# A change to a kernel

A Trainium2 kernel in raw Bass. Each change is traced through the code before it is run; then its result is given, and at the end why.

## The inputs

From the reference program:

~~~python
D_MODEL = 1024
BATCH = 1
SEQ = 512
DEPTH = 1
CHUNK = 64
Q_BLOCK = 128
ROPE_THETA = 500000.0
EPS = 1e-6
NEG = -1e30
MLA_HEADS = 8
MLA_Q_LORA = 384
MLA_KV_LORA = 256
MLA_NOPE = 64
MLA_ROPE = 32
MLA_V = 64
DSA_HEADS = 8
DSA_HEAD_DIM = 64
DSA_ROT = DSA_HEAD_DIM // 4
IDX_HEADS = 8
IDX_DIM = 64
IDX_ROT = IDX_DIM // 4
DSA_TOPK_MAX = 256
N_GROUPS = 8
EXPERTS_PER_GROUP = 4
N_EXPERTS = N_GROUPS * EXPERTS_PER_GROUP
EXPERT_FF = 256
TOPK_IN_GROUP = 2
IN_SIZES = (
    MLA_Q_LORA,
    MLA_KV_LORA,
    MLA_ROPE,
    DSA_HEADS * DSA_HEAD_DIM,
    DSA_HEADS * DSA_HEAD_DIM,
    DSA_HEADS * DSA_HEAD_DIM,
    IDX_HEADS * IDX_DIM,
    IDX_DIM,
    IDX_HEADS,
    D_MODEL,
    D_MODEL,
)
IN_WIDTH = sum(IN_SIZES)
N_META = 16
CONV_WIDTH = D_MODEL
CONV_KERNEL = 31
RWKV_HEAD = 64
RWKV_HEADS = D_MODEL // RWKV_HEAD
RWKV_WIDTH = RWKV_HEADS * RWKV_HEAD
DECAY_LORA = 64
ICLR_LORA = 64
GATE_LORA = 160
D_FF = 2816
FFN_KERNEL = 3
ALPHA = (2.0 * DEPTH) ** 0.25
def setup_inputs(seed=0):
    out = dict(first_inputs(seed))
    for name, value in second_inputs(seed + 1).items():
        if name != "x":
            out[name + "_2"] = value
    return out
def setup_inputs(seed=0):
    import zlib
    import numpy as np
    out = dict(_drawn_inputs(seed))
    spreads = {}
    factors = {'mla_q_norm_g': 2.944, 'b_router_group': 2.857, 'b_router_expert': 3.609}
    for name, (base, spread) in spreads.items():
        noise = np.random.default_rng([zlib.crc32(name.encode()), seed]).standard_normal(out[name].shape)
        drawn = base * np.exp(spread * noise) if base else spread * noise
        out[name] = __import__('jax').numpy.asarray(drawn.astype(out[name].dtype))
    for name, factor in factors.items():
        out[name] = (out[name] * factor).astype(out[name].dtype)
    return out
~~~

## The kernel

This version passes the check below. Parts that the changes do not touch are left out, as marked.

~~~python
from contextlib import ExitStack
import numpy as np
import concourse.bass as bass
from concourse import mybir
F32 = mybir.dt.float32
F32R = mybir.dt.float32r
ALU = mybir.AluOpType
ACT = mybir.ActivationFunctionType
AX = mybir.AxisListType.X
P = 128
D = 1024
KD = D // P
T1 = 512
META = 16
T2 = T1 + META
RING = 4
# ... lines 17 to 32 left out
SLAB_COUNTS = [
# ... lines 34 to 38 left out
    ("g_up", 2), ("gate_b", 8), ("rw_out", 8), ("w_o2", 8), ("ffn_up", 2 * NF), ("ffn_down", NF),
]
SLAB0, _n = {}, 0
for _name, _c in SLAB_COUNTS:
    SLAB0[_name] = _n
# ... lines 44 to 49 left out
    ("norm_mix_g", 8), ("mla_q_norm_g", 3), ("mla_kv_norm_g", 2), ("norm_ffn_g", 8), ("final_norm_g", 8),
    ("ln_in_g", 8), ("ln_in_b", 8), ("b_gate", 16), ("conv_dw", 8 * TAPS), ("conv_dw_b", 8),
    ("conv_ln_g", 8), ("conv_ln_b", 8), ("mu", 27), ("w0", 8), ("a0", 8), ("k_k", 8), ("k_a", 8),
    ("r_k", 8), ("lnx_g", 8), ("lnx_b", 8), ("ln1_g", 8), ("ln1_b", 8), ("ffn_dw", 3 * 2 * NF),
    ("ln2_g", 8), ("ln2_b", 8), ("router", 8 * 40), ("w_i", 64), ("meta", 8 * META),
]
PCOL, _n = {}, 0
for _name, _c in PARAM_COLS:
    PCOL[_name] = _n
    _n += _c
N_PARAMS = _n
CONST0 = [("ident", P), ("mean1024", P), ("ones64", P), ("mean64", P), ("eps", 4)]
# ... lines 62 to 68 stand in the diff
        out[name] = n
        n += c
    return out, n
C0, N0 = offsets(CONST0)
C1, N1 = offsets(CONST1)
C2, N2 = offsets(CONST2)
EPS_RMS, EPS_LN, EPS_GN = 0, 1, 2
def shape_constants():
    f = np.float32
    eye = np.eye(P, dtype=f)
    blk = np.kron(np.eye(2, dtype=f), np.ones((64, 64), f))
    c0 = np.zeros((P, N0), f)
    c0[:, C0["ident"]:][:, :P] = eye
    c0[:, C0["mean1024"]:][:, :P] = 1.0 / D
    c0[:, C0["ones64"]:][:, :P] = blk
    c0[:, C0["mean64"]:][:, :P] = blk / 64
    c0[:, C0["eps"]:][:, :4] = np.array([1e-6, 1e-5, 64e-5, 0], f)
    c1 = np.zeros((P, N1), f)
    c1[:, C1["mean384"]:][:, :P] = f(1.0 / QL)
    c1[:, C1["mean256"]:][:, :P] = f(1.0 / KVL)
    def rotation(starts, rot):
        half = rot // 2
        m, cos, sin = np.zeros((P, P), f), np.ones((P, T1), f), np.zeros((P, T1), f)
        inv = (f(500000.0) ** (-np.arange(half, dtype=f) * f(2.0) / f(rot))).astype(f)
        ang = (np.arange(T1, dtype=f)[:, None] * inv[None, :]).astype(f)
        for s in starts:
            for i in range(half):
                m[s + i + half, s + i] = -1.0
                m[s + i, s + i + half] = 1.0
                for r in (s + i, s + i + half):
                    cos[r], sin[r] = np.cos(ang[:, i]), np.sin(ang[:, i])
# ... lines 100 to 104 left out
        c1[:, C1["sin" + name]:][:, :T1] = sin
    c1[0:64, C1["causal"] + T1 - 64:C1["causal"] + T1] = NEG
    c1[:, C1["rev8"]:][:, :8] = np.arange(8, 0, -1)
    c1[:, C1["rev32"]:][:, :32] = np.arange(32, 0, -1)
    c1[:, C1["before"]:][:, :P] = np.arange(P)[:, None] < np.arange(P)[None, :]
    c1[:, C1["ones"]:][:, :P] = 1.0
    c1[:, C1["iota"]:][:, :P] = np.arange(P)
    c2 = np.zeros((P, N2), f)
    s, t = np.arange(P)[:, None], np.arange(P)[None, :]
    for l in range(6):
        b = 1 << l
        c2[:, C2["levels"] + l * P:][:, :P] = (s // (2 * b) == t // (2 * b)) & (s // b % 2 == 0) & (t // b % 2 == 1)
# ... lines 117 to 122 stand in the diff
    k, n = w.shape
    kt, nt = -(-k // P), -(-n // width)
    full = np.zeros((kt * P, nt, P), w.dtype)
    padded = np.zeros((kt * P, nt * width), w.dtype)
    padded[:k, :n] = w
    full[:, :, :width] = padded.reshape(kt * P, nt, width)
    b = full.reshape(kt, P, nt, P).transpose(2, 0, 1, 3).reshape(nt * kt, P, P)
    pad = -b.shape[0] % 8
    if pad:
        b = np.concatenate([b, np.zeros((pad, P, P), w.dtype)])
    return b.reshape(-1, 8, P, P).transpose(0, 2, 1, 3).reshape(-1, P, 8 * P)
def rows512(w):
    pad = -w.shape[0] % 256
    w = np.concatenate([w, np.zeros((pad, w.shape[1]), w.dtype)]) if pad else w
    return w.reshape(-1, 2, P, 512).transpose(0, 2, 1, 3).reshape(-1, P, 1024)
def lay_out(a):
    w_in, w2 = a["w_in"][0], a["w_in_2"][0]
    o = np.cumsum([0, QL, KVL, ROPE_D, 512, 512, 512, 512, HD, HEADS, D, D])
    part = [w_in[:, o[i]:o[i + 1]] for i in range(11)]
    c = 2 * D
    s = {"c_q": blocks(part[0]), "c_kv": blocks(part[1]),
         "k_r": blocks(w_in[:, o[2] - 64:o[3]], width=96),
         "q_b": blocks(part[3]), "k_b": blocks(part[4]), "v_b": rows512(part[5]),
         "q_i": blocks(part[6]), "k_i": blocks(np.concatenate([part[7], part[7]], 1)),
# ... lines 147 to 157 left out
         "wa_up": np.concatenate([a["w_decay_up_2"][0], a["a_up_2"][0]])[None],
# ... lines 159 to 192 left out
    c0, c1, c2 = shape_constants()
# ... lines 194 to 199 left out
def halves(t):
    return [(0, t)] if t <= 512 else [(0, t // 2), (t // 2, t)]
def fold(ap, t):
    return ap.rearrange("p (h w) -> p h w", h=len(halves(t)))
def program(nc, x_t, slabs, moe_slabs, params_d, router_bias, const0, const1, const2, out):
    top = ExitStack()
    with top:
        count = [0]
        def sem(name):
            count[0] += 1
            return top.enter_context(nc.semaphore(name))
        def sbt(ctx, name, shape, dt=F32):
            return ctx.enter_context(nc.sbuf_tensor(name, shape, dt))
# ... lines 213 to 216 left out
        acc = [top.enter_context(nc.psum_tensor(f"acc{j}", [P, 2, 512], F32)) for j in range(4)]
        ring = [sbt(top, f"ring{j}", [P, 1024]) for j in range(RING)]
        par = sbt(top, "par", [P, N_PARAMS])
        c0 = sbt(top, "c0", [P, N0])
        slab_in = [sem(f"slab_in{j}") for j in range(RING)]
        slab_used = sem("slab_used")
        chains = {e: [sem(f"{e}_chain"), 0] for e in ("dve", "act", "pool")}
        def link(e, eng, ins):
            c = chains[e]
            c[1] += 1
            ins.then_inc(c[0], 1)
            eng.wait_ge(c[0], c[1])
        def k0(name, n=P, at=0):
            return c0[:, C0[name] + at:C0[name] + at + n]
        def pcol(name, k, rows=P):
            return par[0:rows, PCOL[name] + k:PCOL[name] + k + 1]
        def A(j, t, rows=P, r0=0):
            n = len(halves(t))
            return acc[j][r0:r0 + rows, 0:n, 0:t // n]
# ... lines 236 to 241 left out
        def load_slabs(sp, name=None):
# ... lines 243 to 247 left out
            for n in range(issued[0], stop):
                if n - RING in split_rank:
                    sp.wait_ge(lo_made, split_rank[n - RING] + 1)
                elif n >= RING:
                    sp.wait_ge(*freed_by[n - RING])
                sp.dma_start(ring[n % RING][:, :], slabs[n]).then_inc(slab_in[n % RING], 16)
            issued[0] = stop
        def slab_wait(pe, n):
            pe.wait_ge(slab_in[n % RING], 16 * (n // RING + 1))
# ... lines 257 to 266 left out
        class Weights:
# ... lines 268 to 272 left out
            def act(self, act, n):
# ... lines 274 to 278 left out
                slab_wait(act, n)
                if n - self.depth >= self.first:
                    act.wait_ge(*freed_by[n - self.depth])
                nc.scalar.activation(self.hi[n % self.depth][:, :], ring[n % RING][:, :], ACT.Copy).then_inc(hi_made, 1)
            def pool(self, pool, n):
                pool.wait_ge(hi_made, split_rank[n] + 1)
                nc.gpsimd.tensor_tensor(self.lo[n % self.depth][:, :], ring[n % RING][:, :],
                                        self.hi[n % self.depth][:, :].bitcast(F32), ALU.subtract).then_inc(lo_made, 1)
# ... lines 287 to 305 left out
        class Operand:
# ... lines 307 to 312 left out
            def act(self, act, first=0, end=None):
                for k in range(first, end or self.kt):
                    nc.scalar.activation(self.hi[:, k, :], self.x(k), ACT.Copy).then_inc(x_hi, 1)
            def dve(self, dve):
                for k in range(self.kt):
                    dve.wait_ge(x_hi, self.base + k + 1)
                    nc.vector.tensor_tensor(self.lo[:, k, :], self.x(k), self.hi[:, k, :].bitcast(F32),
                                            ALU.subtract).then_inc(x_lo, 1)
# ... lines 321 to 334 left out
        def pe_tiles(pe, w, name, kt, nt, x, t, ready, freed, rows=P, first=0, slots=4):
            n_blocks = nt * kt
            for i in range(nt):
# ... lines 338 to 340 left out
                for k in range(kt):
                    b = i * kt + k
                    n, at = SLAB0[name] + b // 8, b % 8 * P
                    if w is None:
                        if b % 8 == 0:
                            slab_wait(pe, n)
                        pairs = [(ring[n % RING], x(k))]
                    else:
                        if b % 8 == 0:
                            hi, lo = w.wait(pe, n)
# ... lines 351 to 365 left out
        norm_sems = [sem("norm_" + n) for n in ("summed", "centred", "squared", "sq_used", "rooted", "scaled")]
        norm_base = [0] * len(norm_sems)
        def normalize(tag, src, dst, kt, t, mean, gain, bias=None, eps=EPS_RMS, func=None):
            centre = bias is not None
            summed, centred, squared, sq_used, rooted, scaled = norm_sems
            b_ = {id(s): norm_base[i] for i, s in enumerate(norm_sems)}
            for i, n in enumerate((1, kt, kt, kt, 1, kt)):
                norm_base[i] += n if centre or norm_sems[i] not in (summed, centred, scaled) else 0
            wait = lambda eng, s, n: eng.wait_ge(s, b_[id(s)] + n)
            with ExitStack() as ctx:
                sq = [sbt(ctx, f"{tag}_sq{i}", [P, t]) for i in range(4)]
                std = sbt(ctx, tag + "_std", [P, t])
                rstd = sbt(ctx, tag + "_rstd", [P, t])
                with block() as b:
                    @b.tensor
                    def _(pe):
# ... lines 382 to 387 left out
                        for k in range(kt):
                            wait(pe, squared, k + 1)
# ... lines 390 to 394 left out
                    def _(act):
                        for k in range(kt):
                            if centre:
                                wait(act, centred, k + 1)
                            if k >= 4:
                                wait(act, sq_used, k - 3)
                            nc.scalar.activation(sq[k % 4][:, :], (dst if centre else src)(k),
                                                 ACT.Square).then_inc(squared, 1)
                        wait(act, sq_used, kt)
                        nc.scalar.activation(fold(std[:, :], t), A(1, t), ACT.Sqrt,
                                             bias=k0("eps", 1, eps)).then_inc(rooted, 1)
                        if centre:
                            for k in range(kt):
                                wait(act, scaled, k + 1)
                                nc.scalar.activation(dst(k), dst(k), func or ACT.Identity, scale=gain(k),
                                                     bias=bias(k))
                    @b.vector
                    def _(dve):
                        if centre:
                            wait(dve, summed, 1)
                            for k in range(kt):
                                nc.vector.tensor_tensor(fold(dst(k), t), fold(src(k), t), A(0, t),
                                                        ALU.subtract).then_inc(centred, 1)
# ... lines 418 to 457 left out
        def attention_part(att, xt, h, k1):
# ... lines 459 to 474 left out
            with ExitStack() as px, block() as b:
# ... lines 476 to 479 left out
                def _(pe):
                    i = 0
                    for name, n in SLAB_COUNTS[:9]:
                        pe_tiles(pe, w, name, KD, n, hx, T1, tile_ready, tile_out,
                                 rows=96 if name == "k_r" else P, first=i)
                        i += n
                    pe.wait_ge(tile_out, i)
                    for k in range(KD):
                        n = SLAB0["v_b"] + k // 2
                        if k % 2 == 0:
                            hi, lo = w.wait(pe, n)
# ... lines 491 to 504 left out
                def _(act):
                    w.begin(act, ["c_q"], hx)
                    def take(i):
                        name, d, f = dests[i]
                        act.wait_ge(tile_ready, i + 1)
                        rows = 96 if name == "k_r" else P
# ... lines 511 to 534 left out
            with block() as b:
# ... lines 536 to 550 left out
                def _(act):
                    for i in range(16):
                        act.wait_ge(up_ready, i + 1)
                        d, rows = (qa, 96) if i < 8 else (ka, 64)
# ... lines 555 to 565 left out
            with ExitStack() as rx, block() as b:
                prod = [sbt(rx, f"rope_prod{i}", [P, T1]) for i in range(2)]
                @b.tensor
                def _(pe):
                    for i, (x, kind) in enumerate(rope_tiles):
                        rows = 96 if kind else P
# ... lines 572 to 577 left out
                def _(dve):
                    for i, (x, kind) in enumerate(rope_tiles):
                        rows = 96 if kind else P
# ... lines 581 to 589 left out
                def _(pool):
                    for i, (x, kind) in enumerate(rope_tiles):
                        rows = 96 if kind else P
# ... lines 593 to 601 left out
            with ExitStack() as ix, block() as b:
# ... lines 603 to 623 left out
                def _(dve):
                    for u, (qt, hd) in enumerate(units):
# ... lines 626 to 630 left out
                        else:
                            dve.wait_ge(rel_used, u)
                            ins = nc.vector.scalar_tensor_tensor(out=s[:, :], in0=rel[u % 4][:, 0:nk], scalar=w,
# ... lines 634 to 711 left out
        def attend(tag, q, key, v, bias, scale, o):
            s_ready, s_out, probs, scaled, pt_ready, pt_out, o_ready, o_out = attend_sems
# ... lines 714 to 810 left out
        def route(h, k1, h_hi, h_lo, comb, rank, passes):
            logits_ready, biased, hot_made, ranked = sem("rt_logits"), sem("rt_biased"), sem("rt_hot"), sem("rt_ranked")
            shifted, exped, paired, exped2 = sem("rt_shifted"), sem("rt_exped"), sem("rt_paired"), sem("rt_exped2")
            turned, rounded, parted = sem("rt_turned"), sem("rt_rounded"), sem("rt_parted")
            with ExitStack() as rx, block() as b:
# ... lines 816 to 847 left out
                            nc.tensor.matmul(acc[0][:, 0, 8 * tok:8 * tok + 8], k1("before" if t == tok else "ones"),
                                             hot[:, t, :], start=(t == 0), stop=(t == tok))
# ... lines 850 to 853 left out
                def _(dve):
# ... lines 855 to 867 left out
                    def first_best(x, top, n, rev, tmp, best, signal=None):
# ... lines 869 to 872 left out
                        ins = v.tensor_tensor(best, tmp, bc(9, n), ALU.is_equal)
# ... lines 874 to 922 left out
        def experts(mx, xt, h, k1):
# ... lines 924 to 936 left out
            scattered, added, moved_on = sem("scattered"), sem("moe_added"), sem("moved_on")
            bank = lambda i: acc[i // 2][:, i % 2, :]
            SCAT = [2, 3, 7]
            with ExitStack() as ex, block() as b:
# ... lines 941 to 981 left out
                def _(pe):
# ... lines 983 to 997 left out
                            mm = nc.tensor.transpose(bank(7)[:, t * P:(t + 1) * P], gm[:, t, :].bitcast(F32), k0("ident"))
                        mm.then_inc(onehot_t, 1)
                    def body(n, g):
# ... lines 1001 to 1003 left out
                        def gate_up(e):
                            if e >= 2:
                                pe.wait_ge(hid_made, n * 4 + e - 1)
                            for i in range(4):
                                hi, lo = slab(number["gate_up", e, i])
# ... lines 1009 to 1021 left out
                                mm = nc.tensor.transpose(bank(4)[:, f * P:(f + 1) * P], hid[e % 2][:, f * P:(f + 1) * P], k0("ident"))
                            mm.then_inc(hid_turned, 1)
                        def down(e):
# ... lines 1025 to 1027 left out
                            for f in range(2):
                                hi, lo = slab(number["down", e, f])
# ... lines 1030 to 1113 left out
                def _(dve):
                    tt = nc.vector.tensor_tensor
# ... lines 1116 to 1119 left out
                    def slots(n):
                        for i in range(2):
                            dve.wait_ge(g_hi, n * 2 + i + 1)
                            at = slice(512 * i, 512 * i + 512)
                            tt(hg[1][:, at], bank(5 + i), hg[0][:, at].bitcast(F32), ALU.subtract).then_inc(g_lo, 1)
                    def body(n, g):
# ... lines 1126 to 1137 left out
                        def turn(e):
                            dve.wait_ge(hid_hi, n * 4 + e + 1)
                            tt(hidt[e % 2][1][:, :], bank(4)[:, 0:FF], hidt[e % 2][0][:, :].bitcast(F32),
                               ALU.subtract).then_inc(hid_lo, 1)
# ... lines 1142 to 1158 left out
                        for i in range(2):
                            dve.wait_ge(y_hi, n * 2 + i + 1)
                            at = slice(512 * i, 512 * i + 512)
                            tt(ys[1][:, at], bank(2 + i), ys[0][:, at].bitcast(F32), ALU.subtract).then_inc(y_lo, 1)
                        slots(n + 1)
                        for k in range(KD):
                            dve.wait_ge(scattered, n * KD + k + 1)
                            tt(xt[:, k, :], xt[:, k, :], bank(SCAT[k % 3]), ALU.add).then_inc(added, 1)
                        rests(22, 24)
                    def next_pass(ps):
# ... lines 1169 to 1171 left out
                        nc.vector.tensor_scalar(rank[:, :, :], rank[:, :, :], -float(P), None, ALU.add).then_inc(moved_on, 1)
# ... lines 1173 to 1178 left out
        def second_block(h):
            with ExitStack() as sx:
                c2 = sbt(sx, "c2", [P, N2])
                def k2(name, n=P, at=0):
                    return c2[:, C2[name] + at:C2[name] + at + n]
                ht = lambda k: h[:, k, :]
                const2_in, meta_in = sem("const2_in"), sem("meta_in")
                with block() as b:
                    @b.sync
                    def _(sp):
                        sp.dma_start(c2[:, :], const2).then_inc(const2_in, 16)
# ... lines 1190 to 1199 left out
        def mixers(rx, h, k2):
            spilled = sem("spilled")
            wa, xg = sbt(rx, "wa", [P, T2]), sbt(rx, "xg", [P, 2, T2])
            r, k, v = (sbt(rx, n, [P, KD, T2]) for n in ("rw_r", "rw_k", "rw_v"))
            with ExitStack() as cx:
# ... lines 1205 to 1210 left out
                with ExitStack() as gx, block() as b:
# ... lines 1212 to 1229 left out
                    def _(dve):
                        hx.dve(dve)
                        nc.vector.memset(cp[:, :, 0:TAPS - 1], 0.0)
                        for i in range(8):
                            dve.wait_ge(glu_sig, i + 1)
                            nc.vector.tensor_tensor(fold(cp[:, i, TAPS - 1:], T2), fold(sg[i % 2][:, :], T2),
                                                    A(2 * i % 4, T2), ALU.mult).then_inc(glu_out, 2)
# ... lines 1237 to 1248 left out
                N_MIX = len(rw_dest)
                SLOTS = 2
                csum = lambda q: A(2 + q % 2, T2)
                with ExitStack() as tx, block() as b:
# ... lines 1253 to 1262 left out
                    def _(act):
                        act.wait_ge(zeroed, 4)
                        def take(i):
                            act.wait_ge(rw_ready, i + 1)
                            if i >= N_MIX:
                                act.wait_ge(conv_done, i - N_MIX + 1)
                                act.wait_ge(rw_out, i)
                                nc.scalar.activation(fold(y1(i - N_MIX), T2), A(i % SLOTS, T2), ACT.Sigmoid,
                                                     bias=pcol("b_gate", i - N_MIX)).then_inc(rw_out, 1)
# ... lines 1272 to 1278 left out
                    def _(pool):
                        nc.gpsimd.tensor_scalar(keep[:, :], par[:, o_mu:o_mu + 27], -1.0, 1.0, ALU.mult,
                                                ALU.add).then_inc(zeroed, 1)
# ... lines 1282 to 1285 left out
                    def _(dve):
# ... lines 1287 to 1289 left out
                        def conv(n):
# ... lines 1291 to 1296 left out
                            else:
                                d = fold(cv[:, q, :], T2) if j == TAPS - 1 else csum(q)
                                ins = nc.vector.scalar_tensor_tensor(out=d, in0=x, scalar=tap(q, j), in1=csum(q),
# ... lines 1300 to 1304 left out
                        def mix(i):
                            dve.wait_ge(rw_shifted, i + 1)
                            nc.vector.scalar_tensor_tensor(out=fold(rw_dest[i], T2), in0=A(i % SLOTS, T2), scalar=keep[:, i:i + 1],
                                                           in1=fold(sh[i % 3][:, 0:T2], T2), op0=ALU.mult, op1=ALU.add).then_inc(rw_out, 1)
# ... lines 1309 to 1321 left out
                normalize("lnconv", lambda q: cv[:, q, :], lambda q: cv[:, q, :], KD, T2, k0("mean1024"),
                          lambda q: pcol("conv_ln_g", q), lambda q: pcol("conv_ln_b", q), EPS_LN, ACT.Silu)
                ya_out, ya_done = sem("ya_out"), sem("ya_done")
                with ExitStack() as px, block() as b:
# ... lines 1326 to 1336 left out
                    def _(dve):
                        vx.dve(dve)
                        for i in range(8):
                            dve.wait_ge(ya_out, i + 1)
                            nc.vector.tensor_tensor(fold(y1(i), T2), fold(y1(i), T2), A(i % 4, T2),
# ... lines 1342 to 1344 left out
                        w.all_pool(pool, ["conv_out"])
                    @b.sync
                    def _(sp):
                        load_slabs(sp, "conv_out")
                        sp.dma_start(h_d, h[:, :, :]).then_inc(spilled, 16)
                        sp.wait_ge(ya_done, 8)
                        sp.dma_start(y_d, cp[:, :, 0:T2]).then_inc(spilled, 16)
                        sp.wait_ge(spilled, 32)
            with ExitStack() as wx:
                lw, a = sbt(wx, "rw_lw", [P, KD, T2]), sbt(wx, "rw_a", [P, KD, T2])
                xt = sbt(wx, "scratch", [P, KD, T1])
                kk = h
# ... lines 1357 to 1363 stand in the diff
            with block() as b:
                @b.scalar
                def _(act):
                    nc.scalar.activation(wa[0:64, :], wa[0:64, :], ACT.Tanh).then_inc(tanhed, 1)
                    for i in range(16):
                        act.wait_ge(up_ready, i + 1)
                        d, name = (lw, "w0") if i % 2 == 0 else (a, "a0")
                        nc.scalar.activation(fold(d[:, i // 2, :], T2), A(i % 4, T2), ACT.Sigmoid,
                                             bias=pcol(name, i // 2)).then_inc(up_read, 1)
                @b.tensor
                def _(pe):
                    pe.wait_ge(tanhed, 1)
                    n = SLAB0["wa_up"]
                    slab_wait(pe, n)
                    for i in range(16):
# ... lines 1379 to 1381 left out
                        for s, (lo, hi) in enumerate(halves(T2)):
                            mm = nc.tensor.matmul(acc[i % 4][:, s, 0:hi - lo], ring[n % RING][r0:r0 + 64, i // 2 * P:i // 2 * P + P],
                                                  wa[r0:r0 + 64, lo:hi], start=True, stop=True)
# ... lines 1385 to 1392 left out
            with ExitStack() as nx, block() as b:
                sq = [xt[:, 2 * i:2 * i + 2, :].rearrange("p a t -> p (a t)")[:, 0:T2] for i in range(4)]
                root = [sbt(nx, f"kk_root{i}", [P, T2]) for i in range(2)]
                scr = sbt(nx, "key_scr", [P, T2])
                omk = sbt(nx, "omk", [P, KD])
                @b.vector
                def _(dve):
# ... lines 1400 to 1403 left out
                    for i in range(8):
# ... lines 1405 to 1410 left out
                        nc.vector.tensor_tensor(kk[:, i, :], kk[:, i, :], root[i % 2][:, :], ALU.mult).then_inc(normed, 1)
                def root_of(act, i):
# ... lines 1413 to 1415 left out
                    nc.scalar.activation(fold(root[i % 2][:, :], T2), A(i % 4, T2), ACT.Sqrt).then_inc(kk_root, 1)
                @b.scalar
                def _(act):
                    for i in range(8):
# ... lines 1420 to 1422 left out
                        nc.scalar.activation(sq[i % 4], kk[:, i, :], ACT.Square).then_inc(kk_sq, 1)
# ... lines 1424 to 1433 left out
                            mm = nc.tensor.matmul(acc[i % 4][:, s, 0:hi - lo], k0("ones64"), sq[i % 4][:, lo:hi],
                                                  start=True, stop=True)
# ... lines 1436 to 1438 left out
            with ExitStack() as nx, block() as b:
# ... lines 1440 to 1443 left out
                def _(dve):
                    def scan(i):
                        link("dve", dve, nc.vector.tensor_scalar(lw[:, i, :], lw[:, i, :], -float(np.exp(-0.5)), None, ALU.mult))
                        nc.vector.tensor_tensor_scan(lw[:, i, :], k2("resets", T2), lw[:, i, :], 0.0, ALU.mult,
                                                     ALU.add).then_inc(scanned, 1)
# ... lines 1449 to 1464 left out
                def _(act):
                    for i in range(8):
# ... lines 1467 to 1470 left out
                        nc.scalar.activation(eu[i % 2][:, :], lw[:, i, :], ACT.Exp).then_inc(e_up, 1)
                        nc.scalar.activation(ed[i % 2][:, :], lw[:, i, :], ACT.Exp, scale=-1.0).then_inc(e_dn, 1)
# ... lines 1473 to 1482 left out
        def recurrence(xt, wa, r, k, v, kk, a, o, wc, k2):
# ... lines 1484 to 1531 left out
            with ExitStack() as nx, block() as b:
# ... lines 1533 to 1548 left out
                def _(pe):
                    mmul = nc.tensor.matmul
                    chunk0 = 0
                    for ti, (t0, n, chunks, nl) in enumerate(tiles):
# ... lines 1553 to 1560 left out
                        for bp in range(2):
                            def gram(m, p):
                                rows = slice(64 * p, 64 * p + 64)
# ... lines 1564 to 1626 left out
                        for j, (c0_, cn) in enumerate(chunks):
# ... lines 1628 to 1630 left out
                            for q in range(8):
                                for p in range(2):
                                    rows = slice(64 * p, 64 * p + 64)
# ... lines 1634 to 1638 left out
                            heads = lambda q: [(p, 64 * (2 * q + p), bank(2)[64 * p:64 * p + 64, q * 64:q * 64 + 64]) for p in range(2)]
# ... lines 1640 to 1645 left out
                        for half in range(2):
                            for q in range(4 * half, 4 * half + 4):
# ... lines 1648 to 1654 left out
                                for j, (c0_, cn) in enumerate(chunks):
                                    for p in range(2):
                                        rows = slice(64 * p, 64 * p + 64)
# ... lines 1658 to 1662 left out
                def _(act):
                    cp_ = lambda d, s_: nc.scalar.activation(d, s_, ACT.Copy)
                    for ti, (t0, n, chunks, nl) in enumerate(tiles):
# ... lines 1666 to 1668 left out
                        for bp in range(2):
# ... lines 1670 to 1677 left out
                            for p in range(2):
                                after(act, ti, "pe", "ug", bp, p)
                                rows = slice(64 * p, 64 * p + 64)
# ... lines 1681 to 1687 left out
                def _(dve):
                    tt = nc.vector.tensor_tensor
                    link("dve", dve, nc.vector.memset(S[0][:, :, :], 0.0))
                    chunk0 = 0
                    for ti, (t0, n, chunks, nl) in enumerate(tiles):
# ... lines 1693 to 1722 left out
                        for j, (c0_, cn) in enumerate(chunks):
                            after(dve, ti, "pe", "u", j)
                            cr = slice(c0_, c0_ + cn)
                            for p in range(2):
                                ins = tt(uv[cr, :, p, :], uv[cr, :, p, :], bank(p)[cr, :].rearrange("p (q t) -> p q t", q=8), ALU.add)
# ... lines 1728 to 1731 left out
                            link("dve", dve, tt(sn[:, :, :], s[:, :, :], bank(2).rearrange("p (q t) -> p q t", q=8), ALU.add))
                            did(tt(sn[:, :, :], sn[:, :, :], wc[:, :, cg:cg + 1].to_broadcast([P, 8, 64]), ALU.mult),
# ... lines 1734 to 1737 left out
                def _(pool):
                    tt = nc.gpsimd.tensor_tensor
                    for ti, (t0, n, chunks, nl) in enumerate(tiles):
                        for bp in range(2):
                            def off_diagonal(l, p):
                                did(tt(OT[l % 2][p][0:n, :, 0:n], at[p][0:n, :, 0:n], mask(k2("levels", P, l * P), n), ALU.mult),
                                    ti, "pool", "ot", bp, l, p)
                            for p in range(2):
                                after(pool, ti, "dve", "gram", bp, p, 0)
                                if bp or ti:
                                    after(pool, *((ti, "pe", "ug", 0, p) if bp else (ti - 1, "pe", "ug", 1, p)))
                                off_diagonal(1, p)
                            for p in range(2):
                                d = MT[p][0:n, :, 0:n]
                                link("pool", pool, tt(d, at[p][0:n, :, 0:n], mask(k2("levels"), n), ALU.mult))
                                did(tt(d, d, mask(k0("ident"), n), ALU.add), ti, "pool", "mt", bp, p)
                            for l in range(2, nl):
                                for p in range(2):
                                    if l > 2:
# ... lines 1757 to 1801 stand in the diff
                    nc.scalar.activation(xg[:, :, :], xg[:, :, :], ACT.Sigmoid).then_inc(sig, 1)
                    for i in range(8):
                        act.wait_ge(centred, i + 1)
# ... lines 1805 to 1844 stand in the diff
                    load_slabs(sp, "g_up")
        def merge(h, y, gb, o):
            back = sem("unspilled")
            g_ready, g_out, o_ready, o_out, y_done = (sem("mg_" + n) for n in ("g_ready", "g_out", "o_ready", "o_out", "y_done"))
            with ExitStack() as px, block() as b:
                hx = Operand(px, "mg", KD, T2)
                w = Weights(px, "mg")
                hx.start(lambda q: h[:, q, :])
                @b.sync
                def _(sp):
                    sp.dma_start(h[:, :, :], h_d).then_inc(back, 16)
                    sp.wait_ge(back, 16)
# ... lines 1857 to 1863 left out
                def _(act):
                    act.wait_ge(back, 16)
                    w.begin(act, ["gate_b"], hx)
                    def take(i):
                        act.wait_ge(g_ready, i + 1)
                        nc.scalar.activation(fold(gb[:, i, :], T2), A(i % 4, T2), ACT.Sigmoid,
                                             bias=pcol("b_gate", 8 + i)).then_inc(g_out, 1)
# ... lines 1871 to 1877 left out
            with ExitStack() as px, block() as b:
# ... lines 1879 to 1896 left out
                def _(pool):
# ... lines 1898 to 1900 left out
                    for i in range(8):
# ... lines 1902 to 1904 left out
                        nc.gpsimd.tensor_tensor(y[:, i, :], y[:, i, :], gb[:, i, :], ALU.add).then_inc(y_done, 1)
# ... lines 1906 to 1910 left out
            with ExitStack() as px, block() as b:
# ... lines 1912 to 1922 left out
                def _(dve):
                    yx.dve(dve)
                    for i in range(8):
                        dve.wait_ge(w_ready, i + 1)
                        nc.vector.scalar_tensor_tensor(out=fold(h[:, i, :], T2), in0=fold(h[:, i, :], T2), scalar=ALPHA,
                                                       in1=A(i % 4, T2), op0=ALU.mult, op1=ALU.add).then_inc(w_out, 1)
# ... lines 1929 to 1936 left out
        def ffn(h):
            up_ready, up_read, tapped, silued, hid_made = (sem("ff_" + n) for n in ("up_ready", "up_read", "tapped", "silued", "hid"))
            dn_ready, dn_out, stored = sem("ff_dn_ready"), sem("ff_dn_out"), sem("out_stored")
            with ExitStack() as fx:
                hid = sbt(fx, "ff_hid", [P, NF, T2])
                with ExitStack() as ux, block() as b:
# ... lines 1943 to 1956 left out
                    def _(act):
                        w.begin(act, ["ffn_up"], hx)
                        act.wait_ge(padded, 4)
                        def take(i):
# ... lines 1961 to 1963 left out
                            nc.scalar.activation(fold(up[i % 4][:, 2:2 + T2], T2), A(i % 4, T2), ACT.Copy).then_inc(up_read, 1)
# ... lines 1965 to 1969 left out
                    def _(dve):
# ... lines 1971 to 1974 left out
                        for i in range(2 * NF):
# ... lines 1976 to 1984 left out
                            nc.vector.scalar_tensor_tensor(out=d, in0=up[i % 4][:, 2:2 + T2], scalar=tap(2), in1=d,
                                                           op0=ALU.mult, op1=ALU.add).then_inc(tapped, 1)
# ... lines 1987 to 2001 left out
                with ExitStack() as dx, block() as b:
# ... lines 2003 to 2019 left out
                    def _(dve):
                        ux.dve(dve)
                        for i in range(8):
                            dve.wait_ge(dn_ready, i + 1)
                            nc.vector.scalar_tensor_tensor(out=fold(h[:, i, :], T2), in0=fold(h[:, i, :], T2), scalar=ALPHA,
                                                           in1=A(i % 4, T2), op0=ALU.mult, op1=ALU.add).then_inc(dn_out, 1)
# ... lines 2026 to 2038 left out
        with ExitStack() as second:
            with ExitStack() as first:
                xt = first.enter_context(nc.sbuf_tensor("xt", [P, KD, T1], F32, side="right"))
# ... lines 2042 to 2056 left out
~~~

## The check

Each version is built for the chip and then run in the instruction-level simulator with its race detector on. The run must end, and the outputs must be finite and agree with the reference within bounds. A version can fail by a data race, a semaphore race, a deadlock, NaN or inf, wrong values, a read of memory that it has not written, or a refusal by the build. The simulator fills memory that was never written with NaN and refuses most reads of bytes that still belong to an earlier tile.

## Change 1, to the kernel above

~~~diff
--- before.py
+++ after.py
@@ -62,7 +62,7 @@
 CONST1 = [("mean384", P), ("mean256", P), ("rot64", P), ("rot96", P), ("cos64", T1), ("sin64", T1),
           ("cos96", T1), ("sin96", T1), ("causal", T1), ("rev8", 8), ("rev32", 32),
           ("before", P), ("ones", P), ("iota", P)]
-CONST2 = [("levels", 6 * P), ("level0_low", P), ("strict", P), ("incl", P), ("resets", T2)]
+CONST2 = [("levels", 6 * P), ("level0_low", P), ("strict", P), ("incl", P), ("resets", T2), ("heads", P)]
 def offsets(table):
     out, n = {}, 0
     for name, c in table:
@@ -117,6 +117,7 @@
     c2[:, C2["level0_low"]:][:, :P] = c2[:, C2["levels"]:][:, :P].T
     c2[:, C2["strict"]:][:, :P] = (s // CH == t // CH) & (s < t)
     c2[:, C2["incl"]:][:, :P] = (s // CH == t // CH) & (s <= t)
+    c2[:, C2["heads"]:][:, :P] = (np.arange(P)[None, :] % 16 == 2 * (np.arange(P)[None, :] // 16) + np.arange(P)[:, None] // 64) / f(64)
     c2[:, C2["resets"]:][:, :T2] = np.arange(T2)[None, :] % CH != 0
     return c0, c1, c2
 def blocks(w, width=P, rows=None):
@@ -1357,7 +1358,7 @@
                 wc = sbt(wx, "rw_wc", [P, KD, 9])
                 decay_and_keys(xt, wa, r, k, v, kk, a, lw, wc, k2)
                 recurrence(xt, wa, r, k, v, kk, a, lw, wc, k2)
-                group_norm_and_gate(xt, r, k, v, lw, xg)
+                group_norm_and_gate(xt, r, k, v, lw, xg, k2)
                 merge(h, r, k, lw)
         def decay_and_keys(xt, wa, r, k, v, kk, a, lw, wc, k2):
             tanhed, up_ready, up_read = sem("tanhed"), sem("wu_ready"), sem("wu_read")
@@ -1757,45 +1758,60 @@
                                         after(pool, ti, "pe", "x", bp, l - 2, p)
                                     off_diagonal(l, p)
                     pool.wait_ge(pool_did, base["pool"])
-        def group_norm_and_gate(xt, r, k, v, o, xg):
+        def group_norm_and_gate(xt, r, k, v, o, xg, k2):
             meaned, centred, squared, varred, rooted = (sem("gn_" + n) for n in ("meaned", "centred", "squared", "varred", "rooted"))
-            scaled, shifted, prod_made, bonus, bonus_read = (sem("gn_" + n) for n in ("scaled", "shifted", "prod", "bonus", "bonus_read"))
+            inverted, spread, scaled, shifted = (sem("gn_" + n) for n in ("inverted", "spread", "scaled", "shifted"))
+            prod_made, bonus, bonus_read = (sem("gn_" + n) for n in ("prod", "bonus", "bonus_read"))
             added, g_ready, gated, sig = (sem("gn_" + n) for n in ("added", "g_ready", "gated", "sig"))
             with ExitStack() as nx, block() as b:
                 view = lambda i: xt[:, 2 * i:2 * i + 2, :].rearrange("p a t -> p (a t)")[:, 0:T2]
                 sq, prod = [view(0), view(1)], [view(2), view(3)]
-                root = [sbt(nx, f"gn_root{i}", [P, T2]) for i in range(2)]
-                bon = [sbt(nx, f"gn_bon{i}", [P, T2]) for i in range(2)]
+                root = sbt(nx, "gn_root", [16, T2])
+                of_heads = lambda i: k2("heads", 16, 16 * i)
+                own = sbt(nx, "gn_own", [16, 16, 64])
+                to_channels = lambda i: own[:, 2 * i:2 * i + 2, :].rearrange("p a t -> p (a t)")
+                owned = sem("gn_owned")
                 @b.tensor
                 def _(pe):
-                    def over(j, mat, x):
+                    def over(j, mat, x, rows=P, start=True, stop=True):
                         for s, (lo, hi) in enumerate(halves(T2)):
-                            mm = nc.tensor.matmul(acc[j][:, s, 0:hi - lo], mat, x[:, lo:hi], start=True, stop=True)
+                            mm = nc.tensor.matmul(acc[j][0:rows, s, 0:hi - lo], mat, x[:, lo:hi], start=start, stop=stop)
                         return mm
-                    n = SLAB0["g_up"]
-                    for i in range(8):
-                        if i >= 1:
-                            pe.wait_ge(centred, i)
-                        over(0, k0("mean64"), o[:, i, :]).then_inc(meaned, 1)
+                    def variance(i):
+                        pe.wait_ge(squared, i + 1)
+                        over(2, of_heads(i), sq[i % 2], 16, i == 0, i == 7).then_inc(varred, 1)
+                    for i in range(8):
+                        if i >= 2:
+                            pe.wait_ge(centred, i - 1)
+                        over(i % 2, k0("mean64"), o[:, i, :]).then_inc(meaned, 1)
                         pe.wait_ge(prod_made, i + 1)
                         if i >= 1:
                             pe.wait_ge(bonus_read, i)
-                        over(2, k0("ones64"), prod[i % 2]).then_inc(bonus, 1)
-                        pe.wait_ge(squared, i + 1)
+                        over(3, k0("ones64"), prod[i % 2]).then_inc(bonus, 1)
                         if i >= 1:
-                            pe.wait_ge(rooted, i)
-                        over(1, k0("mean64"), sq[i % 2]).then_inc(varred, 1)
-                        if i == 0:
-                            pe.wait_ge(sig, 1)
-                            slab_wait(pe, n)
-                            slab_wait(pe, n + 1)
-                        else:
-                            pe.wait_ge(gated, i)
+                            variance(i - 1)
+                    variance(7)
+                    n = SLAB0["g_up"]
+                    pe.wait_ge(sig, 1)
+                    slab_wait(pe, n)
+                    slab_wait(pe, n + 1)
+                    pe.wait_ge(centred, 8)
+                    pe.wait_ge(bonus_read, 8)
+                    pe.wait_ge(inverted, 1)
+                    pe.wait_ge(owned, 1)
+                    def gate(i):
+                        if i >= 2:
+                            pe.wait_ge(gated, i - 1)
                         for q in range(2):
-                            for s, (lo, hi) in enumerate(halves(T2)):
-                                mm = nc.tensor.matmul(acc[3][:, s, 0:hi - lo], ring[(n + q) % RING][:, i * P:(i + 1) * P],
-                                                      xg[:, q, lo:hi], start=(q == 0), stop=(q == 1))
+                            mm = over(2 + i % 2, ring[(n + q) % RING][:, i * P:(i + 1) * P], xg[:, q, :], P, q == 0, q == 1)
                         mm.then_inc(g_ready, 1)
+                    for i in range(8):
+                        if i >= 2:
+                            pe.wait_ge(scaled, i - 1)
+                        over(i % 2, to_channels(i), root).then_inc(spread, 1)
+                        if i >= 1:
+                            gate(i - 1)
+                    gate(7)
                     freed_by[n] = freed_by[n + 1] = (g_ready, 8)
                 @b.scalar
                 def _(act):
@@ -1805,40 +1821,48 @@
                         if i >= 2:
                             act.wait_ge(varred, i - 1)
                         nc.scalar.activation(sq[i % 2], o[:, i, :], ACT.Square).then_inc(squared, 1)
-                        act.wait_ge(varred, i + 1)
-                        if i >= 2:
-                            act.wait_ge(scaled, i - 1)
-                        nc.scalar.activation(fold(root[i % 2][:, :], T2), A(1, T2), ACT.Sqrt,
-                                             bias=k0("eps", 1, EPS_GN)).then_inc(rooted, 1)
+                    act.wait_ge(varred, 8)
+                    nc.scalar.activation(fold(root[:, :], T2), A(2, T2, 16), ACT.Sqrt,
+                                         bias=k0("eps", 1, EPS_GN)[0:16, :]).then_inc(rooted, 1)
+                    for i in range(8):
                         act.wait_ge(scaled, i + 1)
                         nc.scalar.activation(o[:, i, :], o[:, i, :], ACT.Identity, scale=pcol("lnx_g", i),
                                              bias=pcol("lnx_b", i)).then_inc(shifted, 1)
                 @b.vector
                 def _(dve):
                     tt = nc.vector.tensor_tensor
-                    for i in range(8):
-                        dve.wait_ge(meaned, i + 1)
-                        tt(fold(o[:, i, :], T2), fold(o[:, i, :], T2), A(0, T2), ALU.subtract).then_inc(centred, 1)
-                        if i >= 2:
-                            dve.wait_ge(bonus, i - 1)
+                    def product(i):
                         nc.vector.scalar_tensor_tensor(out=prod[i % 2], in0=r[:, i, :], scalar=pcol("r_k", i), in1=k[:, i, :],
                                                        op0=ALU.mult, op1=ALU.mult).then_inc(prod_made, 1)
-                        dve.wait_ge(bonus, i + 1)
-                        if i >= 2:
-                            dve.wait_ge(added, i - 1)
-                        tt(fold(bon[i % 2][:, :], T2), fold(v[:, i, :], T2), A(2, T2), ALU.mult).then_inc(bonus_read, 1)
-                        dve.wait_ge(rooted, i + 1)
-                        link("dve", dve, nc.vector.reciprocal(root[i % 2][:, :], root[i % 2][:, :]))
-                        tt(o[:, i, :], o[:, i, :], root[i % 2][:, :], ALU.mult).then_inc(scaled, 1)
+                    def gate(i):
                         dve.wait_ge(added, i + 1)
                         dve.wait_ge(g_ready, i + 1)
-                        tt(fold(o[:, i, :], T2), fold(o[:, i, :], T2), A(3, T2), ALU.mult).then_inc(gated, 1)
+                        tt(fold(o[:, i, :], T2), fold(o[:, i, :], T2), A(2 + i % 2, T2), ALU.mult).then_inc(gated, 1)
+                    product(0)
+                    for i in range(8):
+                        dve.wait_ge(meaned, i + 1)
+                        tt(fold(o[:, i, :], T2), fold(o[:, i, :], T2), A(i % 2, T2), ALU.subtract).then_inc(centred, 1)
+                        if i + 1 < 8:
+                            if i >= 1:
+                                dve.wait_ge(bonus, i)
+                            product(i + 1)
+                        dve.wait_ge(bonus, i + 1)
+                        tt(fold(v[:, i, :], T2), fold(v[:, i, :], T2), A(3, T2), ALU.mult).then_inc(bonus_read, 1)
+                    dve.wait_ge(rooted, 1)
+                    nc.vector.reciprocal(root[:, :], root[:, :]).then_inc(inverted, 1)
+                    for i in range(8):
+                        dve.wait_ge(spread, i + 1)
+                        tt(fold(o[:, i, :], T2), fold(o[:, i, :], T2), A(i % 2, T2), ALU.mult).then_inc(scaled, 1)
+                        if i >= 2:
+                            gate(i - 2)
+                    gate(6)
+                    gate(7)
                 @b.gpsimd
                 def _(pool):
+                    nc.gpsimd.tensor_copy(own[:, :, :], k0("ident")[0:16, 0:16].unsqueeze(2).to_broadcast([16, 16, 64])).then_inc(owned, 1)
                     for i in range(8):
                         pool.wait_ge(shifted, i + 1)
-                        pool.wait_ge(bonus_read, i + 1)
-                        nc.gpsimd.tensor_tensor(o[:, i, :], o[:, i, :], bon[i % 2][:, :], ALU.add).then_inc(added, 1)
+                        nc.gpsimd.tensor_tensor(o[:, i, :], o[:, i, :], v[:, i, :], ALU.add).then_inc(added, 1)
                     pool.wait_ge(added, 8)
                 @b.sync
                 def _(sp):
~~~

### Trace

1. The hunks in order.
 - `CONST2` gains `("heads", P)`, so `N2` grows by 128 columns, 512 B per partition in `c2`.
 - `shape_constants` fills `heads`.
 - The call passes `k2`, and `group_norm_and_gate` takes it.
 - Semaphores `inverted`, `spread` and `owned` are new.
 - `root` shrinks from two `[P, T2]` to one `[16, T2]`, `bon` goes, and `own` `[16, 16, 64]` is new.
 - PE: means in acc0/acc1, variance in acc2 rows 0:16 over eight matmul pairs, bonus in acc3, then spread in acc0/acc1 and gate in acc2/acc3.
 - ACT: one Sqrt on 16 rows.
 - DVE: the bonus is multiplied into `v`, there is one reciprocal, and the scale is read from PSUM.
 - Pool: builds `own`, adds `v`, and no longer waits on `bonus_read`.

2. Is the `heads` matrix right? Column c = 16i + h holds 1/64 where h == 2i + p//64. For i=0, partitions 0-63 hit column 0 and 64-127 hit column 1. For i=3 they hit h=6 and 7, for i=7 h=14 and 15. `k2("heads", 16, 16 * i)` takes exactly those 16 columns. Each matmul adds zero to the other heads' rows, so after i=7 row h holds the mean square of head h. The bool divided by `f(64)` fits the float32 array. `C2` offsets come from `offsets(CONST2)`, and `resets` keeps its place because `heads` is last.

3. Who writes `c2` before the read? `sp.dma_start(c2[:, :], const2)` in `second_block` does, over the full `N2`. `k2` is a parameter of `mixers`, which makes the call. `k2` data already feeds the earlier decay and recurrence blocks. The wait on `const2_in` is in lines left out, and so is `block()`.

4. Spread operand: `own[p, h, t] = ident[p, h]`, so `own[:, 2i:2i+2, :]` flattened is `[16, 128]`, column m equal to 1 where p == 2i + m//64. The matmul with `root` `[16, T2]` has K=16, M=128, N=264, and gives channel m the value of head 2i + m//64. That equals the old per-channel 1/sqrt. Both operands start at partition 0 and are contiguous. Pool reads and writes SBUF only.

5. PSUM geometry: `halves(528)` is (0,264),(264,528); each half lies in its own bank of `[P, 2, 512]`, 1056 B of 2048. The variance group stays open in acc2 over i=0..7. Does another `start=True` clear its bits? In that time PE writes acc0, acc1 and acc3 only, which are other banks; the Trainium skill's PSUM page limits the clear to the bank containing the output. `i == 0` starts both halves and the later ones accumulate. ACT reads `A(2, T2, 16)`, rows 0:16, all written. The bias is `[0:16, :]` of a one-column slice, matching 16 rows.

6. First phase by hand.
 - DVE: `product(0)` → prod_made 1. i=0: meaned 1, centred 1, `product(1)` → prod_made 2, bonus 1, bonus_read 1. i=1: meaned 2, centred 2, bonus ≥1 frees prod[0], `product(2)`, then bonus ≥2.
 - PE i=0: acc0 mean, prod_made ≥1, acc3 bonus. i=1: acc1 mean, prod_made ≥2, bonus_read ≥1, bonus, then `variance(0)` with squared ≥1. i=2: centred ≥1 frees acc0, prod_made ≥3 (made in DVE's i=1), bonus_read ≥2.
 - ACT i: centred i+1 and varred i-1, so i=2 waits varred ≥1, which is `variance(0)`, the last reader of sq[0].
 - Middle, i=5: PE centred ≥4, prod_made ≥6 from DVE's i=4, bonus_read ≥5 from DVE's i=4, then `variance(4)` with squared ≥5. ACT's square 4 needs centred 5 and varred 3, both given by then.
 - Last: DVE i=7 skips the product; PE i=7 has prod_made 8; `variance(7)` needs squared 8, which needs varred 6. `varred` reaches 8. No cycle appears.

7. ACT after varred 8 runs Sqrt, rooted 1; DVE reciprocal on `root`, inverted 1. PE waits `inverted`, `owned`, `centred` 8 and `bonus_read` 8 before spread. Thus acc0/acc1 are drained by DVE, acc3 is drained, and acc2 was read by ACT before rooted, before inverted. No pair of engines shares a bank here.

8. Second phase.
 - PE: spread 1, spread 2, `gate(0)`; i=2 scaled ≥1, spread 3, `gate(1)`; i=3 scaled ≥2, spread 4, `gate(2)` with gated ≥1.
 - DVE: scaled 1, 2, 3, then `gate(0)` with added ≥1 and g_ready ≥1 → gated 1. `added` comes by scaled → shifted → added.
 - i=6: PE issues spread 7, then `gate(5)` needs gated ≥4, which DVE's i=5 gave by `gate(3)`. i=7: spread 8, `gate(6)` needs gated ≥5, given in DVE's i=6. `gate(7)` needs gated ≥6, from DVE's i=7, `gate(5)`, whose g_ready 6 precedes. Finally DVE does gates 6 and 7. The loop ends.
 - The spread into acc[i%2] for i≥2 waits scaled i-1, the reader of tile i-2; gate into acc[2+i%2] waits gated i-1 likewise.
 - Gate pairs: q=0 starts both halves, q=1 accumulates both, with no other write to those banks between.

9. Does DVE's second write of `o` race with its own subtraction? The Trainium skill's VectorE page says a DRAIN does not make same-engine read-after-write safe. Here each multiply waits `spread`, and PE waited `pe.wait_ge(centred, 8)` first, so completion is carried. The squares that read `o` precede varred 8. `gate` reads `o` after `added`.

10. Pool lost `bonus_read`. Is `v[:, i]` complete? Pool waits shifted i+1, ACT waited scaled i+1, DVE waited spread i+1, and PE waited `bonus_read` 8. The chain holds for all tiles. Removed `bon` took its `added` guard with it; `v` has one slice per tile, so nothing is reused. `v` is overwritten in place, and `merge(h, r, k, lw)` does not take it.

11. Is PE's weight read safe? `sig` and both `slab_wait` calls precede the first gate; `freed_by` names g_ready 8, reached after `gate(7)`. The removed DVE `link` also counted its own increment, so the chain stays consistent.

12. Space: in this block 8448 B become 2112 + 4096 = 6208 B. Elsewhere `c2` costs 512 B more; those totals are cut off by the omissions. The function's semaphores go from 14 to 17; the whole count is not printed.

13. Forecast: no fault found. The riskiest new access is Pool's read of `v[:, i]` without its own wait, closed by `pe.wait_ge(bonus_read, 8)` ahead of `spread`. What remains is a space or semaphore limit in unprinted parts. The version should pass.

Verdict before the run: it passes the check (chance of passing: 88 in 100).

### Result

The version passed the check. It also gave the right result on a Trainium2 chip.

## Why change 1 passed

A near version deadlocked:

~~~text
DeadlockException: Deadlock detected!
simulate(): machine quiescent with 42 timeline(s) still parked — deadlock:
  core 0 I-16034: parked on SemWait { wait: SyncWait { sync_type: semaphore, id: 233, ant_name: Some("gn_gated"), wait_mode: sem_ge_imm, wait_value: Some(1), wait_reg: None }, receive_overhead_ns: 29 }
  core 0 I-16112: parked on SemWait { wait: SyncWait { sync_type: semaphore, id: 226, ant_name: Some("gn_scaled"), wait_mode: sem_ge_imm, wait_value: Some(3), wait_reg: None }, receive_overhead_ns: 8 }
[cut]
~~~

From that version to this one:

~~~diff
--- before.py
+++ after.py
@@ -1800,12 +1800,17 @@
                     pe.wait_ge(inverted, 1)
                     pe.wait_ge(owned, 1)
+                    def gate(i):
+                        if i >= 2:
+                            pe.wait_ge(gated, i - 1)
+                        for q in range(2):
+                            mm = over(2 + i % 2, ring[(n + q) % RING][:, i * P:(i + 1) * P], xg[:, q, :], P, q == 0, q == 1)
+                        mm.then_inc(g_ready, 1)
                     for i in range(8):
                         if i >= 2:
                             pe.wait_ge(scaled, i - 1)
-                            pe.wait_ge(gated, i - 1)
-                        over(2 * i % 4, to_channels(i), root).then_inc(spread, 1)
-                        for q in range(2):
-                            mm = over((2 * i + 1) % 4, ring[(n + q) % RING][:, i * P:(i + 1) * P], xg[:, q, :], P, q == 0, q == 1)
-                        mm.then_inc(g_ready, 1)
+                        over(i % 2, to_channels(i), root).then_inc(spread, 1)
+                        if i >= 1:
+                            gate(i - 1)
+                    gate(7)
                     freed_by[n] = freed_by[n + 1] = (g_ready, 8)
                 @b.scalar
@@ -1833,5 +1838,5 @@
                         dve.wait_ge(added, i + 1)
                         dve.wait_ge(g_ready, i + 1)
-                        tt(fold(o[:, i, :], T2), fold(o[:, i, :], T2), A((2 * i + 1) % 4, T2), ALU.mult).then_inc(gated, 1)
+                        tt(fold(o[:, i, :], T2), fold(o[:, i, :], T2), A(2 + i % 2, T2), ALU.mult).then_inc(gated, 1)
                     product(0)
                     for i in range(8):
@@ -1848,5 +1853,5 @@
                     for i in range(8):
                         dve.wait_ge(spread, i + 1)
-                        tt(fold(o[:, i, :], T2), fold(o[:, i, :], T2), A(2 * i % 4, T2), ALU.mult).then_inc(scaled, 1)
+                        tt(fold(o[:, i, :], T2), fold(o[:, i, :], T2), A(i % 2, T2), ALU.mult).then_inc(scaled, 1)
                         if i >= 2:
                             gate(i - 2)
~~~

The risk sits in the second phase, where PE and DVE wait on each other with DVE's gates two tiles late. DVE's trip i runs `dve.wait_ge(spread, i + 1)`, the scale, and only then `gate(i - 2)`, so the first `gated` increment needs spread 3.

The near version put `pe.wait_ge(gated, i - 1)` before the spread. At i=2 PE waits for gated 1 before issuing spread 3, while DVE waits for spread 3 before `gate(0)`: a cycle. The message shows a wait on `gn_gated` for 1, likely PE's, and one on `gn_scaled` for 3, likely ACT's `act.wait_ge(scaled, i + 1)` at i=2, stalled because DVE never makes scaled 3.

The passing version moves that wait into PE's `gate(i)`, called as `gate(i - 1)` after `over(i % 2, to_channels(i), root)`. Spread 3 now needs only scaled 1. The first wait on gated 1 is in `gate(2)`, after spread 4, and DVE reaches `gate(0)` with spread 3 and g_ready 1. The renamed banks keep spread in acc0/acc1 and gate in acc2/acc3. They do not break the cycle; the order of waits does.

The rule comes from the code: a wait placed ahead of an increment must not need work that follows a wait on that increment.

The trace in hindsight. The forecast was right. Step 8 decided it: it put spread 3 and `gate(1)` before the first wait on gated 1, and placed DVE's `gate(0)` after scaled 3, which is the order the near version broke. Its late trips recount correctly: `gate(5)` needs gated 4, `gate(6)` needs 5, `gate(7)` needs 6.



Step 3 left `const2_in` and `block()` to omitted lines, and step 12 left the space and semaphore totals open; the passing build and run settle these for this version. Step 13 named Pool's read of `v` as the riskiest access. Its closing chain through `bonus_read` holds, but the near run shows the tighter spot was the placement of PE's `gated` wait, closed in step 8 and not named at the end.

To carry over. When a consumer's second stage is delayed by two tiles in a software-pipelined loop, check at the first trip with a reuse wait that the producer issues the tile the consumer needs before it waits on that delayed stage.
